# A change to a kernel

A Trainium2 kernel in raw Bass. Each change is traced through the code before it is run; then its result is given, and at the end why.

## The inputs

From the reference program:

~~~python
D_MODEL = 1024
BATCH = 1
SEQ = 256
DEPTH = 2
HEAD_DIM = 64
BLOCK = 128
LRU_WIDTH = D_MODEL // 2
LRU_BLOCKS = 8
LRU_BLOCK = LRU_WIDTH // LRU_BLOCKS
CONV_WIDTH = 4
LRU_C = 8.0
FOX_HEADS = (D_MODEL // 2) // HEAD_DIM
DIL_HEADS = (D_MODEL // 2) // HEAD_DIM
DIL_PATTERN = ((128, 1), (512, 4), (2048, 16))
SWA_Q_HEADS = (D_MODEL // 2) // HEAD_DIM
SWA_KV_HEADS = 2
SWA_WINDOW = 128
MEM_LEN = 256
XA_HEADS = 4
XA_HEAD_DIM = D_MODEL // XA_HEADS
D_FF = 4 * D_MODEL
ROPE_THETA = 10000.0
EPS = 1e-6
N_EVEN = (DEPTH + 1) // 2
N_ODD = DEPTH // 2
FOX_W = FOX_HEADS * HEAD_DIM
DIL_W = DIL_HEADS * HEAD_DIM
SWA_QW = SWA_Q_HEADS * HEAD_DIM
SWA_KW = SWA_KV_HEADS * HEAD_DIM
AB_IN = 2 * LRU_WIDTH + 3 * FOX_W + FOX_HEADS
AB_MIX = LRU_WIDTH + FOX_W
CD_IN = 3 * DIL_W + SWA_QW + 2 * SWA_KW
CD_MIX = DIL_W + SWA_QW
DEPTH_2 = 1
GRID_W = 64
N_Q_HEADS = 8
N_KV_HEADS = 2
ATTN_WIDTH = N_Q_HEADS * HEAD_DIM
KV_WIDTH = N_KV_HEADS * HEAD_DIM
Q_BLOCK = 128
DN_HEADS = 8
def setup_inputs(seed=0):
    out = dict(first_inputs(seed))
    for name, value in second_inputs(seed + 1).items():
        if name != "x":
            out[name + "_2"] = value
    return out
def setup_inputs(seed=0):
    import zlib
    import numpy as np
    out = dict(_drawn_inputs(seed))
    spreads = {}
    factors = {'lru_b_a': 8.0,
     'lru_b_i': 3.425,
     'cd_sink': 8.0,
     'xa_norm': 3.073,
     'b_ada_2': 5.005,
     'norm1_w_2': 3.358,
     'q_norm_w_2': 8.0,
     'k_norm_w_2': 8.0,
     'dn_norm_w_2': 7.719,
     'norm2_w_2': 3.332}
    for name, (base, spread) in spreads.items():
        noise = np.random.default_rng([zlib.crc32(name.encode()), seed]).standard_normal(out[name].shape)
        drawn = base * np.exp(spread * noise) if base else spread * noise
        out[name] = __import__('jax').numpy.asarray(drawn.astype(out[name].dtype))
    for name, factor in factors.items():
        out[name] = (out[name] * factor).astype(out[name].dtype)
    return out
~~~

## The kernel

This version passes the check below. Parts that the changes do not touch are left out, as marked.

~~~python
import itertools
import math
from contextlib import ExitStack
import numpy as np
import concourse.bass as bass
from concourse import mybir
F32 = mybir.dt.float32
ALU = mybir.AluOpType
ACT = mybir.ActivationFunctionType
AX = mybir.AxisListType
P = 128
S = 256
D = 1024
DC = D // P
TT = S // P
FF = 4096
FC = FF // P
HD = 64
NE = 16
# ... lines 20 to 25 left out
UNIT = DC * 512
# ... lines 27 to 44 left out
def constants():
    c = np.zeros((P, NCON), np.float32)
    def put(name, a):
        at, n = CONS[name]
        a = np.asarray(a, np.float32).reshape(a.shape[0], -1)
        c[:a.shape[0], at:at + n] = a
    i = np.arange(P)
    put("ident", np.eye(P))
# ... lines 53 to 69 stand in the diff
    inv = np.float32(10000.0) ** (-np.arange(32, dtype=np.float32) / np.float32(32))
    ang = pos[None, :] * inv[i % 32][:, None]
# ... lines 72 to 81 stand in the diff
    def blocks(m):
        return m.reshape(2, P, S).transpose(1, 0, 2)
    put("m_fox", blocks(np.where(d >= 0, 0.0, NEG)))
    times = ((d >= 0) & (d <= 128)).astype(int) + ((d >= 0) & (d % 4 == 0)) + ((d >= 0) & (d % 16 == 0))
    put("m_dil", blocks(np.where(times > 0, np.log(np.maximum(times, 1)), NEG)))
    put("m_swa", blocks(np.where((d >= 0) & (d <= 127), 0.0, NEG)))
    put("neg", np.stack([np.where(s <= t, 0.0, NEG), np.where(s >= t, 0.0, NEG)], 1))
# ... lines 89 to 93 left out
def dense_units(a):
    ada_units = {}
    units = []
    def unit(w, r0, nr, c0, ncol):
        units.append((w, r0, nr, c0, ncol))
# ... lines 99 to 106 left out
    for layer in range(2):
# ... lines 108 to 114 left out
        for i in range(8):
            unit(a["mlp_w_up"][layer], 0, D, 512 * i, 512)
            if i in ADA_AFTER_UP:
                modulation()
        for i, (c, r) in enumerate(itertools.product(range(0, D, 512), range(0, FF, D))):
# ... lines 120 to 127 stand in the diff
    unit(a["w_in_2"], 0, D, 2848, 512)
    unit(a["w_in_2"], 0, D, 3360, 512)
    for c0 in (3872, 4384):
        unit(a["w_in_2"], 0, D, c0, 512)
    unit(a["w_attn_up_2"], 0, 512, 0, D)
    unit(a["w_dn_up_2"], 0, 512, 0, D)
    matrix(a["w_o_2"])
    return units, ada_units, gates_at
def program(nc, a, out, plan):
    ctx = ExitStack()
    with ctx:
# ... lines 139 to 145 left out
        arena, lru_w_, rtp = sb("arena", 13104), sb("lru_w", 1024), sb("root_pairs", 1024)
        more, rt, rs, sml = sb("more", 1280), sb("root", S), sb("rstd", S), sb("sml", 856)
        extra = sb("extra", UNIT)
        pb = ctx.enter_context(nc.psum_tensor("pb", [P, 8, 512], F32))
        def view(t, at, *shape):
            v = t[:, at:at + math.prod(shape)]
            if len(shape) == 2:
                return v.rearrange("p (a b) -> p a b", a=shape[0])
            if len(shape) == 3:
                return v.rearrange("p (a b c) -> p a b c", a=shape[0], b=shape[1])
            return v
# ... lines 157 to 159 left out
        def con(name, *shape):
            return view(cons, CONS[name][0], *(shape or (CONS[name][1],)))
# ... lines 162 to 167 left out
        qT, kT, vt, yT = (view(arena, 2048 * i, *((2, 1024) if i == 2 else (DC, S))) for i in range(4))
        pr2, pr, pT = view(arena, 8192, 4, 2, S), view(arena, 9216, 2, 2, S), view(arena, 10240, 2, 512)
        sq, epsm = view(arena, 8192, DC, S), view(more, 1152, P)
        raw_x = view(arena, 6144, DC, S)
        up, uc = view(side, 0, 4, 259), view(side, 1040, 4, S)
        gt = view(arena, 6144, 4, S)
        lru_w = view(lru_w_, 0, 8, P)
        l_r, l_i, l_a = view(side, 0, 4, S), view(arena, 8192, 4, S), view(arena, 9216, 4, S)
        l_g = view(lru_w_, 0, 4, S)
        fz = [arena[0:8, 1024 + S * i:1024 + S * (i + 1)] for i in range(4)]
        fy = [arena[0:8, 3072 + S * i:3072 + S * (i + 1)] for i in range(4)]
        cc = view(arena, 3072 + 3 * S, S)
        zr, ra, rb = view(arena, 6144, 14, S), view(arena, 9728, 2, S), view(arena, 10240, 2, S)
        hid, hrelu = view(arena, 0, FC, S), view(more, 0, 2, 512)
        c_row = view(arena, 9216, D)
        us1, us2, us4 = view(arena, 11264, 4, S), view(arena, 10240, 4, S), view(arena, 8192, 4, S)
        ut = [view(arena, 12288, 4, P), view(lru_w_, 0, 4, P), view(lru_w_, 512, 4, P), view(rtp, 0, 4, P)]
        uz = [more[:, S * i:S * (i + 1)] for i in range(4)]
        wsum = [view(arena, 10240, 4, S), view(arena, 11264, 4, S), view(arena, 12288, 3, S)]
        hsum = [view(hTt, 512 * i, 4, P) for i in range(4)]
        vw = [view(arena, 6144, 4, S), view(arena, 7168, 4, S), view(arena, 10240, 4, S)]
        mw = [view(arena, 10752, 4, S), view(arena, 11776, 4, S), view(lru_w_, 0, 4, S)]
        mh = [view(more, 0, 4, P), view(more, 512, 4, P), view(rtp, 0, 4, P), view(rtp, 512, 4, P)]
        vh = [view(arena, 11264 + 512 * i, 4, P) for i in range(3)] + [view(more, 0, 4, P)]
        quarters = [more[:, S * i:S * (i + 1)] for i in range(4)]
        cv, cp = view(arena, 0, 12, S), view(arena, 8192, 12, 260)
        dz = view(arena, 6144, 4, S)
# ... lines 195 to 201 stand in the diff
        s_A, s_L, s_R, s_tmp = arena[:, 7168:8192], arena[:, 8192:9216], arena[:, 11312:12336], arena[:, 3840:4096]
        s_RT = s_A
        Tc, T64 = view(arena, 12336, 16, NB), view(arena, 5120, 16, 2 * NB)
        Xc, X6c = view(rtp, 0, 16, NB), view(lru_w_, 0, 16, 2 * NB)
        d_qg, d_kg = view(cons, LATE, 8, P), view(cons, LATE + 1024, 8, P)
        d_kd, d_S = view(arena, 4096, 2, 8, HD), view(arena, 11312, 2, 8, HD)
        d_vf, d_vs, d_v2 = view(more, 0, 2, 8, HD), view(arena, 7168, 2, 8, HD), view(arena, 8192, 2, 8, HD)
# ... lines 209 to 286 left out
        zq_ready, swapped = sem("queries_scaled"), sem("halves_swapped")
# ... lines 288 to 300 left out
        rot_ready = sem("rotated")
# ... lines 302 to 340 left out
        CD = [(stage, p) for stage in ("dil", "swa") for p in range(4)]
# ... lines 342 to 344 left out
        TOK = (slice(0, P), slice(P, S))
# ... lines 346 to 357 left out
        def block_of(layer, which):
            rows_ = kT if which == "k" else qT
            at_ = 4 * (which != "q0")
            return [rows_[:, at_ + 2 * f:at_ + 2 * f + 2, TOK[t]] for t in range(TT) for f in range(2)]
        ROTATED = [qT[:, 0:2, :], qT[:, 2:4, :], kT[:, 0:2, :], kT[:, 2:4, :], qT[:, 4:6, :], qT[:, 6:8, :], kT[:, 4:6, :]]
        def mixer_block(which):
            at_ = 4 if which == "kc" else 8
            return [zr[:, at_ + 2 * f:at_ + 2 * f + 2, TOK[t]] for t in range(TT) for f in range(2)]
        def hid_count(layer, i):
            return 30 * layer + 2 + 4 * i
        def wide_sum(k):
            return wsum[2][:, k, :] if k < 3 else rs[:, :]
        NORMS = ("ab", "mem", "xa0", "mlp0", "cd", "xa1", "mlp1", "final", "n1", "n2")
# ... lines 371 to 374 left out
        pr3 = view(arena, 4096, 2, 2, S)
        def grouped(p, e):
            return (pr, pr3)[p % 2][:, e, :, :], (nmx, mxr)[p % 2][:, e, :], (den, es)[p % 2][:, e, :]
        PAIRS = [gq[:, 0:2, :], gq[:, 2:4, :], gk]
# ... lines 379 to 384 left out
        def copied(eng, *names):
            for name in names:
                b, _, use = fillings[name]
                eng.wait_ge(freed[b], use)
# ... lines 389 to 398 left out
        def _(pe):
            at, bank, hs = [0], [0], [0]
            def fill(name, b=None):
                if b is None:
                    b = bank[0]
                    bank[0] = (b + 1) % 4
                if taken[b]:
                    pe.wait_ge(freed[b], taken[b])
                taken[b] += 1
                fillings[name] = (b, None, taken[b])
                return pb[:, b, :]
            def mark(ins, name, complete=True, u=None):
                b, _, use = fillings[name]
                marks[b] += 1
                ins.then_inc(filled[b], 1)
                if complete:
                    fillings[name] = (b, marks[b], use)
                if u is not None:
                    unit_read[u] = (b, marks[b])
# ... lines 418 to 427 left out
            def mm(o, l, r, st, sp):
                return nc.tensor.matmul(o, l, r, start=st, stop=sp)
# ... lines 430 to 469 left out
            def twice(tag, w, middle=None):
                for g in range(2):
                    if g and middle is not None:
                        middle()
                    ps = fill(f"{tag}{g}")
                    for k in range(DC):
                        last = mm(ps[:, 0:S], w[:, k, g * P:(g + 1) * P], hT[:, k, :], k == 0, k == DC - 1)
                    mark(last, f"{tag}{g}")
# ... lines 478 to 538 left out
            def paired(items, ready, between, lead, values):
                def scores(item):
# ... lines 541 to 545 left out
                    for qb in range(2):
# ... lines 547 to 551 left out
                        if stage == "fox":
                            for e in range(2):
                                at_ = HD * e + 2 * p + e
# ... lines 555 to 567 left out
                def weigh(item):
# ... lines 569 to 573 left out
                    at_ = [512 + HD * (p // 2) if stage == "swa" else HD * (2 * p + e) for e in range(2)]
# ... lines 575 to 835 left out
            def cross(layer):
# ... lines 837 to 839 left out
                for i in range(2):
# ... lines 841 to 849 left out
                    for n, (j, l, r, sums, weights) in enumerate((((0, 0), "11", "11", 0, 0), ((3, 1), "12", "21", 0, 0),
# ... lines 851 to 855 left out
                        if weights:
                            pe.wait_ge(vw_ready, weight_sums(layer, f"v{i}", weights))
# ... lines 858 to 996 left out
            def mixer_rows():
# ... lines 998 to 1007 left out
                for n, (x, (b, side_), l, r, weights) in enumerate(products):
                    if weights:
                        pe.wait_ge(mw_ready, 4 + weights)
                    if n < 4:
                        pv[b] = fill(f"cd_vc{b}", b)
                    for k in range(4):
                        last = nc.tensor.matmul(pv[b][:, FEAT[side_]], rows_[l][:, k, :], cols_[r][:, k, :],
# ... lines 1015 to 1032 stand in the diff
                pe.wait_ge(mv_ready, 4)
            def swa_values():
                copied(pe, "cd_vd0", "cd_vd1")
            def swa_ready():
                pe.wait_ge(rot_ready, 7)
            paired(CD, {"dil": dil_ready, "swa": swa_ready}, between_cd, lambda: rows("cd_vd", hT, w, u, 2 * P, P),
# ... lines 1039 to 1096 left out
            for d in range(2):
                for t in range(TT):
                    for e in range(2):
                        at_ = (2 * d + t) * P
# ... lines 1101 to 1164 left out
            head_sums("qn", [(c, gsq[:, c, :], 5 + c // 2) for c in range(4)] + [(4 + g, gksq[:, g, :], 7) for g in range(2)], 4)
            quarter("dz", w, 1)
            head_spread("qn", range(3), QINV, 2, (5, 6, 7))
# ... lines 1168 to 1177 stand in the diff
                pe.wait_ge(rot_ready, 10)
                copied(pe, "av0", "av1")
            grouped_attention(gqa_ready)
# ... lines 1181 to 1419 left out
        def full(eng, name):
            b, m, _ = fillings[name]
            eng.wait_ge(filled[b], m)
            return pb[:, b, :], freed[b]
        def pairs(ps):
            return ps.rearrange("p (a b) -> p a b", a=2)
# ... lines 1426 to 1428 left out
        def _(sp):
            def row_blocks(t, d, b):
                return t[64 * d + 16 * b:64 * d + 16 * b + 16, :].rearrange("n (i c) -> i n c", i=NB)
            def store_blocks():
# ... lines 1433 to 1437 left out
                sp.dma_start(s_A[0:HD, :], blk_d[0:HD, :]).then_inc(blocks_in, 16)
                sp.dma_start(s_L[HD:P, :], blk_d[HD:P, :]).then_inc(blocks_in, 16)
# ... lines 1440 to 1453 left out
            def load_quarters(places, at):
                for t, where, n in places:
                    sp.dma_start(t[:, where:where + n], units[NDENSE + TWICE][0][:, at:at + n]).then_inc(loaded[SLOTS + 5], 16)
# ... lines 1457 to 1460 left out
            for u in order:
# ... lines 1462 to 1472 left out
                if u == GATES_AT - 4:
                    sp.dma_start(extra[:, :], units[NDENSE][0]).then_inc(loaded[XSLOT], 16)
# ... lines 1475 to 1510 left out
                if u == NDENSE + ESLOT.index(SLOTS + 2):
                    sp.dma_start(arena[:, 8192:8192 + UNIT // 2], w[:, 0:UNIT // 2]).then_inc(loaded[SLOTS + 2], 16)
# ... lines 1513 to 1535 left out
                if before in (up_unit[0, 0], up_unit[1, 0]):
                    full(sp, "norm_mlp0" if before == up_unit[0, 0] else "norm_mlp1")
                    sp.dma_start(c_row, c_d.rearrange("p k -> (p k)").unsqueeze(0).broadcast_to([P, D])).then_inc(c_row_in, 16)
# ... lines 1539 to 1587 left out
        def _(act):
            def fn(o, i, f, **kw):
                return nc.scalar.activation(o, i, f, **kw)
            steps = [0]
            def link(ins):
                steps[0] += 1
                ins.then_inc(act_step, 1)
                act.wait_ge(act_step, steps[0])
            def copy(name, dst, src=lambda ps: ps, scale=1.0):
                ps, free = full(act, name)
                fn(dst, src(ps), ACT.Copy, scale=scale).then_inc(free, 1)
            def squares(src, names=None, signal=None, base=0, dst=sq):
                for c in range(DC):
# ... lines 1601 to 1604 left out
                    fn(dst[:, c, :], src[:, c, :], ACT.Square).then_inc(norm_sq, 1)
            def pair_squares(tag, gain=None):
                for i in range(4):
                    copied(act, f"{tag}{i // 2}_{i % 2}")
                    if gain is not None:
                        fn(raw(2 * i + 1), xT[:, 2 * i + 1, :], ACT.Copy, scale=gain(2 * i + 1)).then_inc(raw_act, 1)
                    fn(sq[:, 2 * i:2 * i + 2, :], xT[:, 2 * i:2 * i + 2, :], ACT.Square).then_inc(norm_sq, 2)
            def root(tag):
                ps, free = full(act, f"norm_{tag}")
                fn(rt[:, :], ps[:, 0:S], ACT.Sqrt, scale=1.0 / D, bias=eps).then_inc(free, 1)
# ... lines 1615 to 1625 left out
            def gates(n):
                ps, free = full(act, f"sg{n // 2}_{n % 2}")
                dst = (sga, sgd)[n // 4]
                fn(dst[:, 2 * (n % 4):2 * (n % 4) + 2, :], pairs(ps), ACT.Tanh, scale=0.5).then_inc(free, 1)
            def paired(items, out_of, more_=None, first_=None):
                def exps(item):
                    stage, p = item
                    for e in range(2):
                        n = first(item) + e
                        act.wait_ge(mx_ready, n + 1)
                        for qb in range(2):
                            row = pr2[:, n % 4, qb, 0:P if qb == 0 else S]
                            ins = fn(row, row, ACT.Exp, bias=nmx[:, e, qb:qb + 1], accum_out=den[:, e, qb:qb + 1])
                        if stage == "swa":
                            ins = fn(es[:, e, :], nmx[:, e, :], ACT.Exp, bias=col("sink", 2 * p + e))
                        ins.then_inc(p_ready, 1)
                def turned(item):
                    for e in range(2):
                        copy(f"t{first(item) + e}", pT[:, e, 0:384], lambda ps: ps[:, 0:384])
                exps(items[0])
                if first_ is not None:
                    first_()
                for i, item in enumerate(items):
                    turned(item)
                    if i + 1 < len(items):
                        exps(items[i + 1])
                    copy(f"early{first(item)}", out_of(i)[:, 0:P], lambda ps: ps[:, 384:512])
                    copy(f"o{first(item)}", out_of(i)[:, P:S], lambda ps: ps[:, 384:512])
                    if more_ is not None:
                        more_(i)
# ... lines 1656 to 1736 left out
            def first_block(layer, which):
                b, m = product_done["cross", layer, which, "1"]
                act.wait_ge(filled[b], m)
                fn(block_of(layer, which)[1], pairs(pb[:, b, :])[:, 0, :].rearrange("p (f t) -> p f t", f=2), ACT.Copy).then_inc(q1_copied, 1)
            def last_block(layer, which):
                b, _, use = fillings[f"x{which}{layer}_0"]
                act.wait_ge(out_ready, blocks_out_of(layer, which, 2))
                fn(block_of(layer, which)[0], pairs(pb[:, b, :])[:, 0, :].rearrange("p (f t) -> p f t", f=2), ACT.Copy).then_inc(freed[b], 1)
            def cross(layer, added):
# ... lines 1746 to 1753 left out
                for i in range(2):
                    b, m = product_done["value", layer, i, 0]
                    act.wait_ge(filled[b], m)
                    fn(vt[:, 0, 512 * i:512 * i + S], pb[:, b, 0:S], ACT.Copy).then_inc(vp_ready, 1)
# ... lines 1758 to 1761 left out
            def up_squares(layer, i):
# ... lines 1763 to 1775 left out
                def square(z, f, t):
                    fn(hid[:, 4 * i + 2 * f:4 * i + 2 * f + 2, TOK[t]], pairs(z), ACT.Square).then_inc(hid_ready, 1)
                product("1")
                act.wait_ge(hid_ready, hid_count(layer, i - 1))
                fn(uz[0], pb[:, fills[0][0], FEAT[0]], ACT.Copy).then_inc(p1_copied, 1)
# ... lines 1781 to 1791 left out
            def mlp(layer):
                pair_squares(f"xo{layer}_", lambda c: col(f"mlp_norm{layer}", c))
                root(f"mlp{layer}")
                for n in range(2):
                    copied(act, f"up{layer}_0_{n}")
                    fn(hid[:, 2 * n:2 * n + 2, :], pairs(hrelu[:, n, :]), ACT.Square).then_inc(hid_ready, 1)
                for i in range(1, 8):
                    up_squares(layer, i)
                for i in range(2):
# ... lines 1801 to 1805 left out
                    fn(quarters[0], ps[:, FEAT[0]], ACT.Copy).then_inc(q_copied, 1)
                    for c in FINISHED[4 * i:4 * i + 4]:
                        copied(act, f"dn{layer}_{c // 4}_{c % 4}")
                        if layer == 0:
                            fn(raw(c), xT[:, c, :], ACT.Copy, scale=col("cd_norm", c)).then_inc(raw_act, 1)
# ... lines 1811 to 1817 left out
            def first_of_mixer(which, scale):
                b, m = product_done["mixer", which, "1"]
                act.wait_ge(filled[b], m)
                fn(mixer_block(which)[1], pb[:, b, FEAT[0]].rearrange("p (f t) -> p f t", f=2), ACT.Copy, scale=scale).then_inc(m1_copied, 1)
            def last_of_mixer(which, scale):
                b, _, use = fillings[f"cd_{which}0"]
                act.wait_ge(mout_ready, 2 * (MIXER.index(which) // 2) + 2)
                fn(mixer_block(which)[0], pb[:, b, FEAT[0]].rearrange("p (f t) -> p f t", f=2), ACT.Copy, scale=scale).then_inc(freed[b], 1)
            def swap_halves(r):
                for p in range(0, P, 32):
                    other = p + 32 if p % 64 == 0 else p - 32
                    fn(ROTATED[r][p:p + 32], zr[other:other + 32, 2 * r:2 * r + 2, :], ACT.Copy).then_inc(swapped, 1)
            first_of_mixer("kc", 1.0)
            for r in range(2):
                act.wait_ge(zq_ready, r + 1)
                swap_halves(r)
            last_of_mixer("kc", 1.0)
            copied(act, "cd_kc0", "cd_kc1")
            swap_halves(2)
            swap_halves(3)
            b, m = product_done["mixer", "vc", "1"]
            act.wait_ge(filled[b], m)
            fn(vt[:, 0, FEAT[0]], pb[:, b, FEAT[0]], ACT.Copy).then_inc(mv_copied, 1)
            first_of_mixer("qd", 0.125)
            last_of_mixer("qd", 0.125)
            for g in range(2):
                copy(f"cd_kd{g}", zr[:, 12 + g, :], lambda ps: ps[:, 0:S])
# ... lines 1845 to 1851 stand in the diff
            fn(rt[:, :], ps[:, 0:S], ACT.Sqrt, scale=1.0 / D, bias=eps2).then_inc(free, 1)
            ps, free = full(act, "norm_final")
            fn(raw(1), ps[:, 0:S], ACT.Sqrt, scale=1.0 / D, bias=eps).then_inc(free, 1)
            shift(0)
            def head_squares(dst, src_):
                fn(dst, src_, ACT.Square).then_inc(l2_sq, 1)
            def head_root(tag, dst, n, scale, w_):
                fn(warms[:, 2 * w_:2 * w_ + 1], eps, ACT.Sqrt)
                ps, free = full(act, f"{tag}_sum")
                fn(dst[0:32 * n, :], ps[0:32 * n, 0:S], ACT.Sqrt, scale=scale, bias=eps[0:32 * n, :]).then_inc(free, 1)
# ... lines 1862 to 1913 left out
            for g in range(2):
                copy(f"ak{g}", gk[:, g, :], lambda ps: ps[:, 0:S])
            copied(act, "ak0", "ak1")
            head_squares(gksq, gk)
            head_root("qn", QROOT, 3, 1.0 / HD, 1)
            act.wait_ge(ekd_ready, 1)
# ... lines 1920 to 1925 stand in the diff
            gates(0)
            silu_tanh(2)
# ... lines 1928 to 1965 left out
            fn(root_tok, ps[:, 32:34], ACT.Sqrt, scale=1.0 / D, bias=eps).then_inc(rt_root, 1)
# ... lines 1967 to 1993 left out
            for i in (1, 3):
                ps, _ = full(act, f"sum{i}")
                fn(hT[:, 2 * i:2 * i + 2, :], pairs(ps), ACT.Copy).then_inc(fin_act, 1)
        @block.vector
        def _(dve):
            V = nc.vector
            steps = [0]
            def link(ins):
                steps[0] += 1
                ins.then_inc(dve_step, 1)
                dve.wait_ge(dve_step, steps[0])
# ... lines 2005 to 2009 left out
            def norm(tag, gain, dst=None, signal=None):
                invert(tag)
                for c in range(DC):
                    V.scalar_tensor_tensor((hT if dst is None else dst)[:, c, :], xT[:, c, :], gain(c), rs[:, :],
                                           ALU.mult, ALU.mult).then_inc(h_ready if signal is None else signal, 1)
# ... lines 2015 to 2019 left out
            def add(tag, gain=None):
                for i in range(4):
                    name = f"{tag}{i // 2}_{i % 2}"
                    ps, free = full(dve, name)
                    V.tensor_tensor(xT[:, 2 * i:2 * i + 2, :], xT[:, 2 * i:2 * i + 2, :], pairs(ps), ALU.add).then_inc(free, 1)
# ... lines 2025 to 2033 left out
            def log1p(t, e_count, res, z):
# ... lines 2035 to 2040 left out
                for k in (15, 13, 11, 9, 7, 5, 3):
                    link(V.scalar_tensor_tensor(t[2], t[2], 1.0 / k, t[1], ALU.add, ALU.mult))
# ... lines 2043 to 2050 stand in the diff
                        ps, free = full(dve, f"s{n}")
                        for qb in range(2):
                            nk = P if qb == 0 else S
                            start = col("sink", 2 * p + e) if stage == "swa" else NEG
                            ins = V.tensor_tensor_reduce(
                                out=pr2[:, n % 4, qb, 0:nk], in0=ps[:, qb * S:qb * S + nk],
                                in1=con(CAUSAL[stage], 2, S)[:, qb, 0:nk],
                                scale=1.0, scalar=start, op0=ALU.add, op1=ALU.max, accum_out=mxr[:, e, qb:qb + 1])
                        ins.then_inc(free, 1)
                        copied(dve, f"s{n}")
                        V.tensor_scalar(nmx[:, e, :], mxr[:, e, :], -1.0, None, ALU.mult).then_inc(mx_ready, 1)
                    for e in range(2):
                        n = first(item) + e
                        masked[0] += 1
                        dve.wait_ge(p_ready, masked[0])
                        if stage == "swa":
                            link(V.tensor_tensor(den[:, e, :], den[:, e, :], es[:, e, :], ALU.add))
                        link(V.reciprocal(den[:, e, :], den[:, e, :]))
                        for qb in range(2):
# ... lines 2070 to 2075 stand in the diff
                h0 = FIRST_HEAD["gqa"]
                for p in range(4):
                    for e in range(2):
                        n = h0 + 2 * p + e
                        ps, free = full(dve, f"s{n}")
                        V.tensor_reduce(grouped(p, e)[1], pairs(ps), AX.X, ALU.max, negate=True).then_inc(mx_ready, 1)
# ... lines 2082 to 2090 left out
            def attention(stage, between=None):
                h0, heads = FIRST_HEAD[stage], HEADS[stage]
                def row_max(h):
                    n = h0 + h
                    ps, free = full(dve, f"s{n}")
                    V.tensor_reduce(nmx[:, n % 2, :], pairs(ps), AX.X, ALU.max, negate=True).then_inc(mx_ready, 1)
# ... lines 2097 to 2125 left out
            V.tensor_scalar(wq8, col("q_norm"), 0.125, None, ALU.mult)
# ... lines 2127 to 2132 left out
            for i in range(2):
                ps, free = full(dve, f"ab_u{i}")
                dve.wait_ge(pads, 1)
                V.tensor_tensor(up[:, 2 * i:2 * i + 2, 3:3 + S], pairs(ps), by_rstd(2), ALU.mult).then_inc(free, 1)
# ... lines 2137 to 2172 left out
            for c in range(4):
                ins = V.tensor_tensor_scan(l_i[:, c, :], l_a[:, c, :], uc[:, c, :], 0.0, ALU.mult, ALU.add)
                link(ins)
                V.scalar_tensor_tensor(yT[:, c, :], l_i[:, c, :], 0.5, gt[:, c, :], ALU.mult, ALU.mult).then_inc(lru_out, 1)
# ... lines 2177 to 2183 left out
            for c in range(DC):
                V.scalar_tensor_tensor(raw(c), memT[:, c, :], col("mem_norm0", c), rs[:, :], ALU.mult, ALU.mult).then_inc(mn_ready, 1)
# ... lines 2186 to 2329 left out
            def rectify(layer, n):
                ps, free = full(dve, f"up{layer}_0_{n}")
                V.scalar_tensor_tensor(pairs(hrelu[:, n, :]), pairs(ps), 0.0, by_rstd(2), ALU.max, ALU.mult).then_inc(free, 1)
# ... lines 2333 to 2502 left out
            def add_square(at):
                c = FINISHED[at]
                dve.wait_ge(norm_sq, 8 * NORMS.index("cd") + at + 1)
                ins = V.tensor_tensor(sq[:, 0, :], sq[:, 0, :], sq[:, c, :], ALU.add)
                if at < DC - 1:
# ... lines 2508 to 2520 stand in the diff
            def after_mixer(which, x):
                b, done = product_done["mixer", which, x]
# ... lines 2523 to 2613 left out
            mixer_22("kc", 1.0)
            mixer_21("kc", 1.0)
            mixer_sum("vc", 4)
            mixer_12("kc", 1.0)
            mixer_sum("vc", 3)
            def rotate_swapped(r):
                both = lambda t: con(t).unsqueeze(1).broadcast_to([P, 2, S])
                dve.wait_ge(swapped, 4 * (r + 1))
                V.tensor_tensor(ra, zr[:, 2 * r:2 * r + 2, :], both("cos1"), ALU.mult)
                link(V.tensor_tensor(ROTATED[r], ROTATED[r], both("sin1"), ALU.mult))
                V.tensor_tensor(ROTATED[r], ROTATED[r], ra, ALU.add).then_inc(rot_ready, 1)
            for r in range(7):
                if r == 2:
                    mixer_sum("qd", 1)
                    mixer_sum("qd", 2)
                    mixer_sum("qd", 3)
                    mixer_sum("qd", 4)
                    mixer_values()
                    mixer_22("qd", 0.125)
# ... lines 2633 to 2645 stand in the diff
            copied(dve, "norm_n1")
            link(V.reciprocal(rs[:, :], rt[:, :]))
            for c in range(DC):
                V.scalar_tensor_tensor(hT[:, c, :], xT[:, c, :], gg[:, c:c + 1], rs[:, :], ALU.mult, ALU.mult).then_inc(hs_ready, 1)
# ... lines 2650 to 2652 left out
            for f in range(4):
                ps, _ = full(dve, f"dk{f}")
                V.tensor_copy(dk_shift[:, f:f + 1], ps[:, S:S + 1])
                V.tensor_tensor(cp[:, 4 + f, 2:2 + S], ps[:, 0:S], rs[:, :], ALU.mult).then_inc(dk_scaled, 1)
# ... lines 2657 to 2669 left out
            def head_inverse(tag, dst, src_, n):
                copied(dve, f"{tag}_sum")
                V.reciprocal(dst[0:32 * n, :], src_[0:32 * n, :]).then_inc(inv_ready, 1)
# ... lines 2673 to 2729 left out
            for r in (2, 3, 0, 1):
                ps, free = full(dve, f"l2{r}")
                z = cv[:, 2 * r:2 * r + 2, :]
                V.scalar_tensor_tensor(z, z, 0.0625 if r < 2 else 0.5, pairs(ps), ALU.mult, ALU.mult).then_inc(free, 1)
# ... lines 2734 to 2740 left out
            for r in range(3):
                ps, free = full(dve, f"qn{r}")
                z = PAIRS[r]
                V.scalar_tensor_tensor(z, z, wq8 if r < 2 else col("k_norm"), pairs(ps), ALU.mult, ALU.mult).then_inc(free, 1)
# ... lines 2745 to 2755 left out
            link(V.tensor_copy(lower[0:HD, :, :], s_A[0:HD, :].rearrange("p (a b) -> p b a", a=NB)))
            for j in range(6):
                substitute(j)
# ... lines 2759 to 2766 stand in the diff
                V.scalar_tensor_tensor(dz[:, 2 * i:2 * i + 2, :], dzt[:, 2 * i:2 * i + 2, :], 1.0, pairs(ps),
                                       ALU.add, ALU.mult).then_inc(free, 1)
# ... lines 2769 to 2790 left out
            for e in range(2):
                ps, free = full(dve, f"X6_{e}1")
                V.tensor_copy(X6c[0:HD, 8 * e:8 * e + 8, :], ps[0:HD, :].rearrange("p (n x) -> p n x", n=8)).then_inc(free, 1)
# ... lines 2794 to 2811 left out
            def open_gate(tag, b):
                dst, n = (sga, b) if tag == "au" else (sgd, b + 4)
# ... lines 2814 to 2816 left out
                V.scalar_tensor_tensor(z, z, 1.0, pairs(ps), ALU.add, ALU.mult).then_inc(free, 1)
# ... lines 2818 to 2833 left out
            for r in range(2):
                ps, free = full(dve, f"on{r}")
                o = d_o[:, 2 * r:2 * r + 2, :]
                V.scalar_tensor_tensor(o, o, col("dn_norm"), pairs(ps), ALU.mult, ALU.mult).then_inc(free, 1)
# ... lines 2838 to 2892 left out
            for e0, n in ((0, EG), (EG, NE - EG)):
                V.tensor_tensor(Ph[:, :, e0 * CAP:(e0 + n) * CAP].rearrange("p t (e r) -> p t e r", e=n),
                                con("slot").unsqueeze(1).unsqueeze(1).broadcast_to([P, TT, n, CAP]),
                                selc[:, :, e0:e0 + n].unsqueeze(3).broadcast_to([P, TT, n, CAP]), ALU.is_equal).then_inc(P_ready, 1)
            dve.wait_ge(P_ready, 2)
            def gated(e):
                V.tensor_tensor(Pq.rearrange("p (t q r) -> p t q r", t=TT, q=4),
                                Ph[:, :, e * CAP:(e + 1) * CAP].unsqueeze(2).broadcast_to([P, TT, 4, CAP]),
                                aff[:, :, e:e + 1].unsqueeze(3).broadcast_to([P, TT, 4, CAP]), ALU.mult).then_inc(PG_ready, 1)
# ... lines 2902 to 2906 left out
            for e in range(NE):
# ... lines 2908 to 2921 left out
                V.tensor_tensor(yq, ps[:, 0:S], rs[:, :], ALU.mult).then_inc(free, 1)
            for i in (0, 2):
                ps, _ = full(dve, f"sum{i}")
                V.tensor_copy(hT[:, 2 * i:2 * i + 2, :], pairs(ps)).then_inc(fin_dve, 1)
def kernel(**inputs):
    import concourse.bacc as bacc
    from concourse.bass_utils import run_bass_kernel_spmd
    a = {k: np.asarray(v) for k, v in inputs.items()}
    def as_cols(v):
# ... lines 2931 to 2936 stand in the diff
        "mem_norm0": as_cols(a["xa_mem_norm"][0]), "mem_norm1": as_cols(a["xa_mem_norm"][1]),
        "mlp_norm0": as_cols(a["mlp_norm"][0]), "mlp_norm1": as_cols(a["mlp_norm"][1]),
        "final_norm": as_cols(a["final_norm"]), "norm1": as_cols(a["norm1_w_2"]), "norm2": as_cols(a["norm2_w_2"]),
# ... lines 2940 to 2946 stand in the diff
    }
    lru_w = np.zeros((P, 8, P), np.float32)
    for i, w in enumerate((a["lru_w_a"][0], a["lru_w_i"][0])):
# ... lines 2950 to 2954 left out
    def grouped(w):
        return np.concatenate([w[:, 0:64], w[:, 0:64], w[:, 64:128], w[:, 64:128], w[:, 128:256]], axis=1)
# ... lines 2957 to 2966 left out
    arrays["w_experts"] = np.concatenate([
        up.transpose(0, 2, 4, 3, 5, 1, 6).reshape(NE, 4, P, UNIT),
        a["w_down_2"][0].reshape(NE, 2, 4, P, D).transpose(0, 1, 3, 2, 4).reshape(NE, 2, P, UNIT)],
        axis=1).reshape(NE * 6, P, UNIT)
    weights = {name: a[name][0] for name in ("ab_w_in", "ab_w_out", "cd_w_in", "cd_w_out", "w_in_2",
                                             "w_attn_up_2", "w_dn_up_2", "w_o_2")}
# ... lines 2973 to 2979 stand in the diff
        part = w[r0:r0 + nr, c0:c0 + ncol].reshape(nr // P, P, ncol).transpose(1, 0, 2)
        if u == len(units) - 1:
            part = part.reshape(P, DC, 2, S).transpose(0, 2, 1, 3)
        arrays["w_dense"][u, :, :nr // P * ncol] = part.reshape(P, -1)
# ... lines 2984 to 2991 left out
~~~

## The check

Each version is built for the chip and then run in the instruction-level simulator with its race detector on. The run must end, and the outputs must be finite and agree with the reference within bounds. A version can fail by a data race, a semaphore race, a deadlock, NaN or inf, wrong values, a read of memory that it has not written, or a refusal by the build. The simulator fills memory that was never written with NaN and refuses most reads of bytes that still belong to an earlier tile.

## Change 1, to the kernel above

~~~diff
--- before.py
+++ after.py
@@ -53,17 +53,6 @@
     put("ones", np.ones((P, P)))
     put("pile", i[:, None] % NB == np.arange(NB)[None, :])
     put("ehd", np.arange(16)[None, None, :] == 2 * np.arange(DC)[None, :, None] + (i // HD)[:, None, None])
-    def rotation(width, sign):
-        m = np.zeros((P, P))
-        h = width // 2
-        for o in range(P):
-            if o % width < h:
-                m[o + h, o] = sign
-            else:
-                m[o - h, o] = 1.0
-        return m
-    put("rot1", rotation(64, 1.0))
-    put("rot2", rotation(32, -1.0))
     s, t = i[:, None], i[None, :]
     put("cum", np.stack([s <= t, s >= t], 1))
     pos = np.arange(S, dtype=np.float32)
@@ -72,10 +61,10 @@
     put("cos1", np.cos(ang))
     put("sin1", np.sin(ang) * np.where(i % 64 < 32, -1.0, 1.0)[:, None])
     fr = np.float32(10000.0) ** (-(np.arange(16, dtype=np.float32) * np.float32(2.0) / np.float32(32)))
-    where = np.where((i % 64 < 32)[:, None], np.floor(pos / 64)[None, :], (pos % 64)[None, :]).astype(np.float32)
+    where = np.where((i % 32 < 16)[:, None], np.floor(pos / 64)[None, :], (pos % 64)[None, :]).astype(np.float32)
     ang = where * fr[i % 16][:, None]
     put("cos2", np.cos(ang))
-    put("sin2", np.sin(ang))
+    put("sin2", np.sin(ang) * np.where(i % 64 < 32, -1.0, 1.0)[:, None])
     q = np.arange(S)[:, None]
     k = np.arange(S)[None, :]
     d = q - k
@@ -120,8 +109,9 @@
             unit(a["mlp_w_down"][layer], r, D, c, 512)
             if i in ADA_AFTER_DOWN:
                 modulation()
-    for c0 in (1280, 768, 1792, 0):
+    for c0 in (1280, 768, 1792):
         unit(a["w_in_2"], 0, D, c0, 512)
+    unit(a["w_q_2"], 0, D, 0, 512)
     unit(a["w_kv_2"], 0, D, 0, 384)
     unit(a["w_in_2"], 0, D, 2304, 512)
     gates_at = len(units)
@@ -195,7 +185,8 @@
         tA, tB = view(arena, 7168, 4, S), view(arena, 8192, 4, S)
         cth, dzt = view(arena, 5120, 4, S), view(more, 0, 4, S)
         gq, gk, gv = view(side, 0, 4, S), view(arena, 3072, 2, S), view(arena, 3584, 2, P)
-        ra2, rb2 = view(arena, 4096, 2, S), view(arena, 4608, 2, S)
+        ra2 = view(arena, 4096, 2, S)
+        swapped2 = [view(arena, at, 2, S) for at in (4608, 9232, 9744)]
         gaT, d_o = view(side, 1024, 4, S), view(side, 0, 4, S)
         ktok, vtok = view(arena, 9216, 2, 512), view(arena, 10240, 2, 512)
         sqk, gsq, gksq = view(arena, 7168, DC, S), view(lru_w_, 0, 4, S), view(rtp, 0, 2, S)
@@ -1015,18 +1006,12 @@
                                                 start=k == 0 and n < 4, stop=k == 3, skip_group_check=True)
                     mark(last, f"cd_vc{b}", True, u if n == 6 else None)
                     product_done["mixer", "vc", x] = (b, marks[b])
-            def turned(*rs):
-                for r in rs:
-                    copied(pe, *(("cd_kd0", "cd_kd1") if r == 6 else ("cd_qd0", "cd_qd1")))
-                    ps = fill(f"rot{r}")
-                    mark(mm(ps, con("rot1"), zr[:, 2 * r:2 * r + 2, :], True, True), f"rot{r}")
             raw_columns("cd_qc", "cd")
             mixer_columns("kc", (6, 7, 4))
             mixer_rows()
             mixer_columns("qd", (6, 7, 4))
             w, u = take()
-            twice("cd_kd", w, lambda: turned(4, 5))
-            turned(6)
+            twice("cd_kd", w)
             def dil_ready():
                 pe.wait_ge(rot_ready, 4)
             def dil_values():
@@ -1168,10 +1153,6 @@
             quarter("dz", w, 2)
             quarter("dz", w, 3, u)
             gates(0, 0, 1)
-            for r in range(3):
-                copied(pe, f"qn{r}")
-                ps = fill(f"rotg{r}", 5 + r)
-                mark(mm(ps, con("rot2"), PAIRS[r], True, True), f"rotg{r}")
             gates(1, 0, 1)
             gates(2, 0, 1)
             def gqa_ready():
@@ -1845,7 +1826,17 @@
             def copy_values():
                 for t in range(TT):
                     copy(f"cd_vd{t}", vt[:, t, 512:640], lambda ps: ps[:, 0:P])
-            paired(CD, lambda c: yT[:, c, :], first_=copy_values)
+            def copy_values_and_swap():
+                copy_values()
+                copied(act, "cd_qd0", "cd_qd1")
+                swap_halves(4)
+            def swap_more(i):
+                if i == 0:
+                    swap_halves(5)
+                elif i == 1:
+                    copied(act, "cd_kd0", "cd_kd1")
+                    swap_halves(6)
+            paired(CD, lambda c: yT[:, c, :], more_=swap_more, first_=copy_values_and_swap)
             cross(1, "cdo")
             mlp(1)
             ps, free = full(act, "norm_n1")
@@ -1920,6 +1911,11 @@
             fn(ekd, ekd, ACT.Exp).then_inc(ekx_ready, 1)
             for t in range(TT):
                 copy(f"av{t}", gv[:, t, :], lambda ps: ps[:, 0:P])
+            for r in range(3):
+                copied(act, f"qn{r}")
+                for p in range(0, P, 32):
+                    other = p + 32 if p % 64 == 0 else p - 32
+                    fn(swapped2[r][p:p + 32], PAIRS[r][other:other + 32], ACT.Copy).then_inc(swapped, 1)
             for i in range(2):
                 ps, _ = full(act, f"dz{i}")
                 fn(dzt[:, 2 * i:2 * i + 2, :], pairs(ps), ACT.Tanh, scale=0.5).then_inc(dzt_ready, 1)
@@ -2043,8 +2039,8 @@
                 link(V.scalar_tensor_tensor(t[2], t[2], 1.0, t[0], ALU.add, ALU.mult))
                 link(V.tensor_scalar(t[0], z, 0.0, None, ALU.max))
                 link(V.scalar_tensor_tensor(res, t[2], 2.0, t[0], ALU.mult, ALU.add))
-            def paired(items, more_=None):
-                for item in items:
+            def paired(items, more_=None, behind=None):
+                for i, item in enumerate(items):
                     stage, p = item
                     for e in range(2):
                         n = first(item) + e
@@ -2070,6 +2066,8 @@
                             row = pr2[:, n % 4, qb, 0:P if qb == 0 else S]
                             ins = V.tensor_scalar(row, row, den[:, e, qb:qb + 1], None, ALU.mult)
                         ins.then_inc(pn_ready, 1)
+                    if behind is not None:
+                        behind(i)
                 if more_ is not None:
                     more_()
             def grouped_attention(between):
@@ -2508,13 +2506,6 @@
                     link(ins)
                 else:
                     ins.then_inc(sum_ready, 1)
-            def rotate(name, z, dst, cs, sn, ta, tb):
-                ps, free = full(dve, name)
-                both = lambda t: con(t).unsqueeze(1).broadcast_to([P, 2, S])
-                V.tensor_tensor(ta, z, both(cs), ALU.mult)
-                V.tensor_tensor(tb, pairs(ps), both(sn), ALU.mult).then_inc(free, 1)
-                copied(dve, name)
-                V.tensor_tensor(dst, ta, tb, ALU.add).then_inc(rot_ready, 1)
             cross(0)
             mlp(0)
             add_square(DC - 1)
@@ -2633,13 +2624,15 @@
                 if r == 4:
                     mixer_21("qd", 0.125)
                     mixer_12("qd", 0.125)
-                if r:
+                if r in (1, 2, 3):
                     dve.wait_ge(rot_ready, r)
                 if r < 4:
                     rotate_swapped(r)
-                else:
-                    rotate(f"rot{r}", zr[:, 2 * r:2 * r + 2, :], ROTATED[r], "cos1", "sin1", ra, rb)
-            paired(CD)
+            def rotate_behind(i):
+                if i < 3:
+                    dve.wait_ge(rot_ready, 4 + i)
+                    rotate_swapped(4 + i)
+            paired(CD, behind=rotate_behind)
             add("cdo")
             cross(1)
             mlp(1)
@@ -2759,8 +2752,11 @@
             for r in range(3):
                 dve.wait_ge(rot_ready, 7 + r)
                 z = PAIRS[r]
-                copied(dve, f"qn{r}")
-                rotate(f"rotg{r}", z, z, "cos2", "sin2", ra2, rb2)
+                both = lambda t: con(t).unsqueeze(1).broadcast_to([P, 2, S])
+                dve.wait_ge(swapped, 4 * (8 + r))
+                V.tensor_tensor(ra2, z, both("cos2"), ALU.mult)
+                link(V.tensor_tensor(swapped2[r], swapped2[r], both("sin2"), ALU.mult))
+                V.tensor_tensor(z, ra2, swapped2[r], ALU.add).then_inc(rot_ready, 1)
             for i in range(2):
                 ps, free = full(dve, f"dz{i}")
                 dve.wait_ge(dzt_ready, i + 1)
@@ -2931,6 +2927,9 @@
         return v.reshape(-1, P).T
     def spread(v):
         return np.broadcast_to(v.reshape(1, -1), (P, v.size))
+    def halves_apart(w):
+        n = w.shape[-1] // HD
+        return w.reshape(-1, n, 2, 2, 16).transpose(0, 1, 3, 2, 4).reshape(w.shape)
     packed = {
         "ab_norm": as_cols(a["ab_norm"]), "cd_norm": as_cols(a["cd_norm"]),
         "xa_norm0": as_cols(a["xa_norm"][0]), "xa_norm1": as_cols(a["xa_norm"][1]),
@@ -2940,7 +2939,8 @@
         "conv_w": as_cols(a["ab_conv_w"]), "conv_b": as_cols(a["ab_conv_b"]),
         "b_a": as_cols(a["lru_b_a"]), "b_i": as_cols(a["lru_b_i"]), "lam": as_cols(a["lru_lambda"]),
         "c": as_cols(a["c_2"]), "b_ada": as_cols(a["b_ada_2"]), "conv2_w": as_cols(a["conv_w_2"]),
-        "q_norm": as_cols(np.tile(a["q_norm_w_2"].ravel(), 2)), "k_norm": as_cols(np.tile(a["k_norm_w_2"].ravel(), 2)),
+        "q_norm": as_cols(np.tile(halves_apart(a["q_norm_w_2"].reshape(1, HD)).ravel(), 2)),
+        "k_norm": as_cols(np.tile(halves_apart(a["k_norm_w_2"].reshape(1, HD)).ravel(), 2)),
         "dn_norm": as_cols(np.tile(a["dn_norm_w_2"].ravel(), 2)),
         "fox_b": as_cols(np.concatenate([a["fox_b_f"].ravel(), np.zeros(P - 8, np.float32)])),
         "sink": spread(a["cd_sink"]), "a_log": spread(a["a_log_2"]), "dt_bias": spread(a["dt_bias_2"]),
@@ -2973,7 +2973,8 @@
     weights |= {name: a[name] for name in ("xa_w_q", "xa_w_kv", "xa_w_o", "mlp_w_up", "mlp_w_down")}
     weights["w_ada_T"] = a["w_ada_2"][0].T.reshape(-1, DC, P).transpose(0, 2, 1).reshape(-1, D)
     weights["cd_w_kv"] = grouped(a["cd_w_in"][0][:, 2048:2304])
-    weights["w_kv_2"] = grouped(a["w_in_2"][0][:, 512:768])
+    weights["w_kv_2"] = grouped(np.concatenate([halves_apart(a["w_in_2"][0][:, 512:640]), a["w_in_2"][0][:, 640:768]], axis=1))
+    weights["w_q_2"] = halves_apart(a["w_in_2"][0][:, 0:512])
     units, ada_units, gates_at = dense_units(weights)
     arrays["w_dense"] = np.zeros((len(units), P, UNIT), np.float32)
     for u, (w, r0, nr, c0, ncol) in enumerate(units):
~~~

### Trace

1. Hunks in order.
   - The `rot1` and `rot2` constants go.
   - `cos2`/`sin2` use `i % 32 < 16` and a sign.
   - A unit now comes from `w_q_2`.
   - `rb2` becomes `swapped2`, at arena 4608, 9232 and 9744.
   - PE loses `turned(4, 5)`, `turned(6)` and the `rotg` matmuls with their `copied(pe, ...)` waits.
   - ACT gains `swap_halves(4..6)` inside `paired`, and twelve copies into `swapped2`.
   - DVE `paired` gains `behind`; `rotate` goes. Rotations 4 to 6 move into `rotate_behind`, and the second rotation is rewritten.
   - The host gains `halves_apart`, applied to the norms, `w_kv_2` and `w_q_2`.

2. Host layout. `reshape(-1, n, 2, 2, 16).transpose(0, 1, 3, 2, 4)` gives per head (half, axis, 16). Row i then has half `(i % 64) // 32`, axis `(i % 32) // 16` and frequency `i % 16`. The new `where` picks the row position for `i % 32 < 16`, which is axis 0. The old `rot2` had sign -1 on the first half, and `sin2` now carries it for `i % 64 < 32`. Queries, keys and both gains are permuted alike; values (640:768) are not. The arithmetic agrees.

3. Semaphore `swapped`. `swap_halves(r)` gives 4 increments each. Rotations 0 to 6 end at 28, and `dve.wait_ge(swapped, 4 * (r + 1))` asks 20, 24 and 28 for r = 4, 5, 6. The `swapped2` copies then reach 32, 36 and 40; `4 * (8 + r)` asks 32, 36, 40. All increments come from ACT, in one order. The counts match.

4. Semaphore `rot_ready`. The first loop makes 4. `rotate_behind(0)` waits 4, trip 1 waits 5, trip 2 waits 6, and the end is 7 for `swa_ready`. The second rotation makes 8, 9 and 10; the waits `7 + r` and PE's 10 fit.

5. Does the new interleaving deadlock?
   - ACT runs `exps(items[0])`, `copy_values`, `swap_halves(4)`, then `turned(items[0])`, `exps(items[1])`, the early and o copies, and swap 5.
   - DVE's `behind(0)` needs swap 4, which follows only DVE's item 0 and PE's `cd_vd`.
   - `behind(1)` needs swap 5, after PE's weighting of item 0. `behind(2)` needs swap 6, after item 1's weighting.
   - Item 4 is the first "swa" item, so `rot_ready` 7 is reached two items ahead.
   - PE's loop order inside `paired` is left out; the printed lines show no cycle.

6. Are the sources of rotations 4 to 6 still intact once `paired` has started? The addresses decide.
   - `zr` is `view(arena, 6144, 14, S)`, floats 6144 to 9728. `zr[:, 8:10]` is 8192 to 8704, `zr[:, 10:12]` is 8704 to 9216, and `zr[:, 12:14]` is 9216 to 9728.
   - `ra` is 9728 to 10240.
   - `pr2` is `view(arena, 8192, 4, 2, S)`, 8192 to 10240, with 512 floats per slot. Slot 0 is `zr[:, 8:10]`, slot 1 is `zr[:, 10:12]`, slot 2 is `zr[:, 12:14]`, and slot 3 is `ra`.
   - All four slots lie on what the moved rotations still use.

7. Formerly all seven rotations preceded `paired(CD)` on DVE, so `zr` and `ra` were finished before the first `pr2` write. Now DVE's item 0 first runs `V.tensor_tensor_reduce(out=pr2[:, n % 4, qb, 0:nk], ...)` for two heads. Only afterwards does `behind(0)` consume `zr[:, 8:10]`. ACT's `swap_halves(4)` comes after `exps(items[0])`, which waited on `mx_ready`, so the score writes precede it.

8. Take item 0 on slots 0 and 1. ACT's exponentials end in `ins.then_inc(p_ready, 1)`. DVE waits on `p_ready`, then writes `row` in place with `V.tensor_scalar(row, row, den[...], ...)` into slot 0. Meanwhile ACT, after `copy_values`, reads `zr[other:other + 32, 8:10, :]`, the same bytes. No wait lies between these two: DVE waits on `swapped` only in `behind(0)`, after the normalising, and ACT does not wait on `pn_ready` before the swap. `copied(act, "cd_qd0", "cd_qd1")` concerns an old PSUM use. PE's `cd_vd` rows, which `copy_values` awaits, do not require the normalised rows on any printed line. That is an unordered read and write across engines; the Trainium skill's architecture page calls engines independent processors ordered only through semaphores.

9. `first(item)` and `FIRST_HEAD` are left out, so could the first slot be 2 instead? Then item 0 uses slots 2 and 3, and `rotate_swapped(4)` writes `ra`, which is slot 3, straight after DVE raised `pn_ready` for it. PE transposes slot 3 for `turned`. DVE waits only on `rot_ready` and `swapped`, and swap 4 precedes ACT's `turned(items[0])`, so PE's read is not awaited. A race exists there too. With a base of slot 0, the same question at `behind(1)`, after item 1 used slots 2 and 3: swap 5 comes before `turned(items[1])`, so the write to `ra` is again unordered with PE's read of slot 3. One of these conflicts occurs for either slot base.

10. Values also suffer: rotation 4 would read probabilities in place of queries on slots 0 and 1, and `ra` would replace probabilities in slot 3. This corruption is present as well, but it shows only in the comparison at the end.

11. `swapped2`. Slots 1 and 2 at 9232 to 10256 overlap `ktok` (9216 to 10240), `vtok` (from 10240) and `cp` (8192 to 11312). Their users at that point are left out, so nothing is concluded. The 32-row ACT copies start at 0, 32, 64 and 96, and the DVE operands are SBUF tiles over all partitions. On DVE the product into `swapped2[r]` is linked before the sum, so that wait covers the second product.

12. Do `yT` outputs harm the late rotations? `yT` is 6144 to 8192, which is `zr[:, 0:8]`, already consumed by rotations 0 to 3. That overlap is closed by `rot_ready` 4 before the first scores.

13. Weighing: counts, layout and progress hold, but `pr2` overlays `zr[:, 8:14]` and `ra`, whose use now continues inside `paired`. The race detector would be expected to meet the unordered access between ACT and DVE, or between DVE and PE, before the output comparison sees wrong values. The forecast is a data race.

Verdict before the run: it fails with a data race (chance of passing: 4 in 100).

### Result

The version failed with a data race.

~~~text
RaceCondition: Single-core race (core 0)
WRITE(arena) without proper synchronization with prior op WRITE(arena) which is Activation instruction #220, but this WRITE is only synchronized with Activation instructions through #219.
Prior Instruction I-7536 : ACT Activation wait:S[mixer_blocks]>=4 out=[dt.float32@arena_set+8192:[[13104, 128], [256, 2], [1, 128]]] in=[dt.float32@pb_set+3072:[[4096, 128], [1, 256]], 0, 0.125, 0] func=ActivationFunctionType.Copy  update:S[bank_freed6]++1
Current Instruction I-9463 : DVE TENSOR_TENSOR_REDUCE_ADD_MAX wait:S[bank_filled4]>=28 out=[dt.float32@arena_set+8192:[[13104, 128], [1, 128]], dt.float32@sml_set+40:[[856, 128], [1, 1]]] in=[dt.float32@pb_set+2048:[[4096, 128], [1, 128]], dt.float32@cons_set+2753:[[3777, 128], [1, 128]], -1000000000000000000000000000000, 1] isa_opcode=174 verify=True op_name=TENSOR_TENSOR_REDUCE_ADD_MAX rd1_en=True subdim=0 shape=CustomDveShape.TTSS imm2=0.0 row=1 perf_max=0 stateful=False 
~~~

## Trying a fix

Steps 6 and 7 found it: `I-9463` is item 0's first DVE score write into `pr2` slot 0, arena 8192; `I-7536` is ACT #220, `last_of_mixer("qd", 0.125)`, writing `zr[:, 8:10]`. All swaps and rotations must precede `paired`, since `pr2` covers their sources and `ra`.

~~~diff
--- before.py
+++ after.py
@@ -1827,15 +1827,10 @@
                 for t in range(TT):
                     copy(f"cd_vd{t}", vt[:, t, 512:640], lambda ps: ps[:, 0:P])
-            def copy_values_and_swap():
-                copy_values()
-                copied(act, "cd_qd0", "cd_qd1")
-                swap_halves(4)
-            def swap_more(i):
-                if i == 0:
-                    swap_halves(5)
-                elif i == 1:
-                    copied(act, "cd_kd0", "cd_kd1")
-                    swap_halves(6)
-            paired(CD, lambda c: yT[:, c, :], more_=swap_more, first_=copy_values_and_swap)
+            copied(act, "cd_qd0", "cd_qd1")
+            swap_halves(4)
+            swap_halves(5)
+            copied(act, "cd_kd0", "cd_kd1")
+            swap_halves(6)
+            paired(CD, lambda c: yT[:, c, :], first_=copy_values)
             cross(1, "cdo")
             mlp(1)
@@ -2625,13 +2620,8 @@
                     mixer_21("qd", 0.125)
                     mixer_12("qd", 0.125)
-                if r in (1, 2, 3):
+                if r:
                     dve.wait_ge(rot_ready, r)
-                if r < 4:
-                    rotate_swapped(r)
-            def rotate_behind(i):
-                if i < 3:
-                    dve.wait_ge(rot_ready, 4 + i)
-                    rotate_swapped(4 + i)
-            paired(CD, behind=rotate_behind)
+                rotate_swapped(r)
+            paired(CD)
             add("cdo")
             cross(1)
~~~

DVE now waits for `swapped` 20, 24 and 28 before its first score write, so ACT's writes and reads of `zr[:, 8:14]` are complete. `mixer_12("qd")` precedes the wait for 20, and the swaps need no score, so no cycle is visible. Both semaphore totals stay. The main risk is a second fault at `swapped2`, whose slots at 9232 and 9744 may still hold live `ktok` or `cp` data. Chance of passing: 69 in 100.

The patched version passed the check.

The run confirms the patched version in the simulator; it was not run on a chip. The patch cures the fault: DVE waits for all of ACT's swaps, which follow ACT #220, and finishes every use of `zr` and `ra` before the first score write. It gives up the overlap of rotations 4 to 6 with `paired`, but PE's rotation matmuls stay gone. "All swaps and rotations must precede `paired`" is too strong: separate storage for `zr[:, 8:14]` and `ra` would also remove this overlap. Of the sources, `pr2` covers only those of rotations 4 to 6; those of rotations 0 to 3 lie in `zr[:, 0:8]`.

## Why change 1 failed

The rule is that a buffer's new first writer must be ordered after the earlier accesses of the same bytes. It comes from the message and from the Trainium skill's statement that engines synchronize only through semaphores.

In the kernel before the change, DVE ran `rotate("rot4", ...)` first. It waited on PE's bank, and PE had done `copied(pe, ...)` on `cd_qd0`, whose `freed` increment comes from that ACT copy. The change removed `turned`, and this chain with it.

A chip would be harmed too (not run): by code order, DVE's item 0 overwrites the queries before `rotate_behind(0)` reads them.

The trace in hindsight. Step 10 is wrong in one detail: rotation 4 reads `zr[:, 8:10]`, which is slot 0 alone; slot 1 is the input of rotation 5. Steps 6 and 7 decided it. The reported pair differs from the one in step 8: it is ACT's earlier `last_of_mixer` write against the first score write. The trace listed the removed `copied(pe, ...)` waits in step 1 but did not follow them to DVE.

The message settles step 9's open slot base as 0: the score write is on slot 0 and is not ordered after ACT #220, so it comes before the wait on `swapped` in `behind(0)` and belongs to item 0. Step 8 rested partly on PE lines left out. The conflict over `ra` on slot 3 cannot arise in the patched version, where every write of `ra` precedes `paired`. Step 11's overlap of `swapped2` remains there, and that version passed in simulation; the chip is not settled by this.

To carry over. When work is moved later past a phase that reuses its buffer by an overlapping view, compare the address ranges. For each wait removed with the old path, list which engine's writes it had ordered for the new first writer.
